# A change to a kernel

A Trainium2 kernel in Tile. Each change is traced through the code before it is run; then its result is given, and at the end why.

## The inputs

From the reference program:

~~~python
D_MODEL = 1024
BATCH = 1
SEQ = 256
DEPTH = 2
GRID_W = 64
CTX_LEN = 256
RET_HEADS = 4
RET_HD = 128
RET_W = RET_HEADS * RET_HD
RET_CHUNK = 128
RET_GN_EPS = 1e-5
NA_HEADS = 8
NA_HD = 64
NA_W = NA_HEADS * NA_HD
NA_KR_MAX = 8
NA_KC = 16
MIX_W = RET_W + NA_W
IN_W = 4 * RET_W + 3 * NA_W
RWKV_HD = 64
RWKV_HEADS = D_MODEL // RWKV_HD
DECAY_LORA = 64
AAA_LORA = 64
GATE_LORA = 160
RWKV_GN_EPS = 64e-5
FFN_HIDDEN = 2816
N_EXPERTS = 8
TOP_K = 2
EXPERT_HIDDEN = 3584
N_EVEN = (DEPTH + 1) // 2
N_ODD = DEPTH // 2
ROPE_BASE = 10000.0
NORM_EPS = 1e-6
F32 = jnp.float32
kernel_name = 'hybrid_retention_natten_rwkv7_moe_dit'
~~~

The reference program's inputs, by name, type and shape:

~~~text
x: float32 [1, 256, 1024]
c: float32 [1, 1024]
ctx: float32 [1, 256, 1024]
c_ctx: float32 [1024]
ada_w: float32 [2, 1024, 6144]
ada_b: float32 [2, 6144]
norm_mix_w: float32 [2, 1024]
norm_ffn_w: float32 [2, 1024]
ev_w_in: float32 [1, 1024, 3584]
ev_ret_decay_f: float32 [1, 4]
ev_ret_decay_b: float32 [1, 4]
ev_ret_gn_w: float32 [1, 512]
ev_na_qn_w: float32 [1, 64]
ev_na_kn_w: float32 [1, 64]
ev_na_rpb: float32 [1, 8, 15, 31]
ev_w_out: float32 [1, 1024, 1024]
ev_ffn_w13: float32 [1, 1024, 5632]
ev_ffn_w2: float32 [1, 2816, 1024]
od_mu: float32 [1, 6, 1024]
od_w_rkv: float32 [1, 3, 1024, 1024]
od_w0: float32 [1, 2, 1024]
od_w1: float32 [1, 2, 1024, 64]
od_w2: float32 [1, 2, 64, 1024]
od_a0: float32 [1, 2, 1024]
od_a1: float32 [1, 2, 1024, 64]
od_a2: float32 [1, 2, 64, 1024]
od_g1: float32 [1, 1024, 160]
od_g2: float32 [1, 160, 1024]
od_k_k: float32 [1, 1024]
od_k_a: float32 [1, 1024]
od_r_k: float32 [1, 1024]
od_ln_w: float32 [1, 1024]
od_ln_b: float32 [1, 1024]
od_w_o: float32 [1, 1024, 1024]
od_router: float32 [1, 1024, 8]
od_moe_w13: float32 [1, 8, 1024, 7168]
od_moe_w2: float32 [1, 8, 3584, 1024]
~~~

## The kernel

This version passes the check below. Parts that the changes do not touch are left out, as marked.

~~~python
from contextlib import ExitStack
import concourse.bass as bass
import concourse.tile as tile
from concourse import mybir
from concourse._compat import with_exitstack
F32 = mybir.dt.float32
F32R = mybir.dt.float32r
BF16 = mybir.dt.bfloat16
I32 = mybir.dt.int32
AF = mybir.ActivationFunctionType
ALU = mybir.AluOpType
AX = mybir.AxisListType
PSUM = bass.MemoryType.PSUM
D = 1024
KC = 8
ADA_PE = (4, 5, 6)
NTOK = 512
LAT = 256
FFC = 22
NE = 8
EH = 3584
# ... lines 22 to 28 stand in the diff
VOFF, NV = {}, 0
for _n, _w in _VCOLS:
    VOFF[_n] = NV
    NV += _w
_CCOLS = [("ident", 128), ("blkones", 128), ("iota", 128), ("tri", 128), ("mask", 256), ("reset", 512),
          ("tokcol", 8)]
COFF, NC_A = {}, 0
for _n, _w in _CCOLS:
# ... lines 37 to 43 left out
class Plan:
    def __init__(self, bufs):
        self.bufs, self.units, self.count = bufs, [], {}
        self.written, self.readers, self.users = {}, {}, {}
    def new(self, tag):
        n = self.count[tag] = self.count.get(tag, -1) + 1
        return tag, n
    def add(self, eng, cost, fn, r=(), w=(), mb=0, after=()):
# ... lines 52 to 74 left out
        after = [[] for _ in range(n)]
# ... lines 76 to 85 left out
        at, start, on = [0.0] * n, [0.0] * n, [None] * n
# ... lines 87 to 99 left out
        for _ in range(n):
# ... lines 101 to 135 left out
def body(ctx: ExitStack, tc: tile.TileContext, A, out, dbg=None):
    nc = tc.nc
    V, S, G, T = nc.vector, nc.scalar, nc.gpsimd, nc.tensor
    cp = ctx.enter_context(tc.tile_pool(name="cp", bufs=1))
    wps = ExitStack()
    wq = {}
    def open_weights(raw, w, **kw):
        wq["raw"], wq["w"] = raw, w
        wq["p"] = wps.enter_context(tc.tile_pool(name="wp", bufs=4, side="right", **kw))
    open_weights(3, 3)
    ps = ctx.enter_context(tc.tile_pool(name="ps", bufs=8, space=PSUM))
    def bank(name="bank"):
        return ps.tile([128, 512], F32, tag="bank", name=name)
# ... lines 149 to 153 left out
    sT = sp.tile([128, 2, D], F32, name="sT")
    nc.sync.dma_start(sT.rearrange("p a b -> p (a b)"),
                      bass.AP(tensor=A["cb"].tensor, offset=A["cb"].offset, ap=[[0, 128], [1, 2 * D]]))
    scol = sp.tile([128, KC, 2], F32, name="scol")
    nc.scalar.dma_start(scol, A["cbc"])
    vec = cp.tile([128, NV], F32, name="vec")
    nc.scalar.dma_start(vec, A["vec"])
    S.activation(sT, sT, AF.Silu)
    S.activation(scol, scol, AF.Silu)
    cst = cp.tile([128, NC_A], F32, name="cst")
# ... lines 164 to 166 left out
    def ccol(name, a=0, b=None):
        o = COFF[name]
        w = dict(_CCOLS)[name]
        return cst[:, o + a:o + (w if b is None else b)]
    ident = ccol("ident")
    blkones = ccol("blkones")
    ones = cp.tile([128, 128], F32, name="ones")
    V.memset(ones, 1.0)
    mhalf = cp.tile([128, 1], F32, name="mhalf")
    V.memset(mhalf, -0.5)
    eps6 = cp.tile([128, 4], F32, name="eps6")
    V.memset(eps6[:, 0:1], 1e-6)
    V.memset(eps6[:, 1:2], 1e-5)
    V.memset(eps6[:, 2:3], 64e-5)
# ... lines 181 to 194 stand in the diff
    def split(src, shape, tag, eng=None, bufs=None, pool=None, n=None):
        pool = pool or wq["p"]
        hi = pool.tile(shape, F32R, tag=tag + "h", name=tag + "h", bufs=bufs)
        lo = pool.tile(shape, F32R, tag=tag + "l", name=tag + "l", bufs=bufs)
        if n is not None:
            hi, lo = hi[:, :n], lo[:, :n]
        S.copy(hi, src)
        (eng or V).tensor_sub(lo, src, hi.bitcast(F32))
        return hi, lo
    def mm3(dst, ah, al, bh, bl, start, stop):
        T.matmul(dst, ah, bh, start=start, stop=False)
        T.matmul(dst, ah, bl, start=False, stop=False)
        T.matmul(dst, al, bh, start=False, stop=stop)
    late = []
    fill = {"ada": [], "n": -4}
    def run_late():
        if late:
            late.pop(0)()
# ... lines 213 to 215 left out
    def ws_split(raw, j, kn=KC, eng=None):
        return split(raw[:, j * kn * 128:(j + 1) * kn * 128].rearrange("p (k m) -> p k m", k=kn), [128, kn, 128], "w",
                     bufs=wq["w"], eng=eng)
    def ws_linear(blocks, rhs, n, evac, per_block=2, kn=KC, eng=None, between=None, pre=()):
# ... lines 220 to 246 left out
    mcol = {}
    for l in range(2):
        for s in range(2):
            mcol[l, s] = cp.tile([128, 48], F32, name=f"mcol{l}{s}")
    acol = {}
    def ada_block(l, b, ctx_too):
        raw = load_raw(A["ada"][l, b])
# ... lines 254 to 262 left out
    def ada_block_pe(i):
        raw = load_raw(A["adac"][i]).rearrange("p (k m) -> p k m", k=KC)
# ... lines 265 to 270 left out
        def add():
            for s in range(2):
                for j in range(2):
                    S.activation(mcol[0, s][:, c + j:c + j + 1], b[:, 2 * j + s:2 * j + s + 1], AF.Identity,
                                 bias=vcol("ada_b0", c + j))
        return add
    def rsqrt_small(a):
        G.tensor_tensor(a, a, mhalf.to_broadcast([128, a.shape[1]]), op=ALU.pow)
# ... lines 279 to 296 left out
    def norm_mod(pool, l, which, n, hf=None, ssq=None, lo_eng=None, each=None):
# ... lines 298 to 300 left out
        sh = [mcol[l, s][:, 3 * which * 8:(3 * which + 1) * 8] for s in range(ns)]
# ... lines 302 to 304 left out
        for k in range(KC):
# ... lines 306 to 309 left out
            if hf is None:
                f = pool.tile([128, NTOK], F32, tag="tmp", name="nf", bufs=5)
                dst = [f[:, s * LAT:(s + 1) * LAT] for s in range(ns)]
            else:
                dst = hf(k)
            for s in range(ns):
                S.activation(dst[s], t[:, s * LAT:(s + 1) * LAT], AF.Identity,
                             bias=sh[s][:, k:k + 1])
# ... lines 318 to 335 left out
    hp = l0.enter_context(tc.tile_pool(name="hp", bufs=1))
    with tc.tile_pool(name="st", bufs=1) as wq["rp"]:
# ... lines 338 to 350 left out
        raw = load_raw(A["w_rq"][0])
        pre = [ws_split(raw, j, eng=G) for j in range(2)]
        wq["rp"] = rp0
        hh, hl = norm_mod(hp, 0, 0, NTOK, ssq=ssq, lo_eng=lambda k: G if k % 2 else V)
    del wq["rp"]
    wq["raw"] = 3
    at = ExitStack()
# ... lines 358 to 374 left out
    def ev_rqk(which):
        def f(m, b):
            sc = 1.0 if which == 0 else 128.0 ** -0.5
# ... lines 378 to 412 left out
        two = []
        return f
    def tm_linear(name, dst, between=None):
        banks = [bank("tm") for _ in range(4)]
        for kh in range(2):
# ... lines 418 to 453 left out
        S.activation(e1, dc[0], AF.Exp, scale=lg[:, h:h + 1])
        S.activation(e2, dc[1], AF.Exp, scale=lg[:, 4 + h:5 + h])
# ... lines 456 to 463 left out
    def retention(h):
# ... lines 465 to 474 left out
        for seg in range(2):
            o = seg * LAT
            sc = bank("sc")
# ... lines 478 to 489 left out
        yb, cb2 = bank("yb"), bank("cr")
# ... lines 491 to 522 left out
        S.activation(f, yt, AF.Copy, scale=vcol("gnw", h))
# ... lines 524 to 548 left out
    def attention(hp2, hh2, seg):
# ... lines 550 to 558 left out
        if seg == 0:
            bias = w2t("bias").rearrange("p (a b) -> p a b", a=2)
# ... lines 561 to 593 left out
    def residual(l, gate, n, ssq=None):
# ... lines 595 to 609 left out
    ws_linear(wblocks("w_outa", 0, 2), lambda k: mix[k], NTOK, residual(0, 2, NTOK), per_block=4, kn=4,
              between=att_tick)
# ... lines 612 to 618 left out
    hh, hl = norm_mod(hp, 0, 1, NTOK, ssq=ssq)
# ... lines 620 to 622 left out
    for gi, gk in enumerate((8, 8, 6)):
        hid = []
# ... lines 625 to 645 left out
    pp = pa.enter_context(tc.tile_pool(name="pp", bufs=1, side="right", reuse_waits="tile"))
    open_weights(3, 4, reuse_waits="tile")
    NP, NG = 2, 4
# ... lines 649 to 680 left out
    def mixed(s, k, n, tag, bufs, pool, eng=None):
# ... lines 682 to 689 left out
    def k_outer(ap, s, nm, n):
        raw = load_raw(ap, nm * 1024)
        ws = [split(raw[:, j * 1024:(j + 1) * 1024].rearrange("p (k m) -> p k m", k=KC), [128, KC, 128], "w",
# ... lines 693 to 710 left out
        S.activation(kr, b, AF.Copy, scale=vcol("k_k", m))
# ... lines 712 to 724 left out
        raw = load_raw(A["wk"][b])
# ... lines 726 to 731 left out
        V.scalar_tensor_tensor(x2, x2, 0.5, hv[k], op0=ALU.mult, op1=ALU.subtract)
# ... lines 733 to 738 left out
    late.extend([ev_later(m, kb[m]) for m in range(4)])
# ... lines 740 to 749 left out
    rts = [xs[1][:, p] for p in range(KC)]
# ... lines 751 to 762 left out
    open_weights(2, 2, reuse_waits="tile")
    rw = ExitStack()
    rw.enter_context(tc.manual_schedule())
    gp_ = rw.enter_context(tc.tile_pool(name="gp", bufs=1, reuse_waits="tile"))
    bs, pr = ExitStack(), ExitStack()
    rp = pr.enter_context(tc.tile_pool(name="rp", bufs=1, reuse_waits="tile"))
    pools = {}
    SPLIT = ("wh", "wl", "ogh", "ogl", "wah", "wal", "wbh", "wbl", "hth", "htl")
    M = gp_.tile([128, 2, 8, NP, CH], F32, name="M")
# ... lines 772 to 775 left out
    og = xs[1]
    MAP = dict(lo=("rp", [128, 2, NTOK], 1), lo2=("rp", [128, 2, 128], 2), sa=("rp", [128, 2, NTOK], 2), Y=("rp", [128, 2, NTOK], 2), Lc=("rp", [128, NTOK], 2),
# ... lines 778 to 783 left out
               UV=("bp", [128, 2, 4, 2, 128], 2), Sd=("bp", [128, NP * 64], 3), rec=("bp", [128, 2, W_LAT + 128], 3), X=("bp", [128, NP * 128], 2),
# ... lines 785 to 790 left out
               hth=("ro", [128, 2, D], 1), htl=("ro", [128, 2, D], 1), rw=("gp", [128, 5, 2, NE], 1),
               rs=("gp", [128, 4, 2], 1), sel=("ro", [128, 2, NE], 1), gate=("ro", [128, 2, NE], 1),
               rank=("ro", [128, 2, NE], 1), cnt=("ro", [128, NE + 1], 1),
# ... lines 794 to 798 left out
    slots = {}
    VG = {"DVE": V, "POOL": G}
    either = lambda c: {"DVE": c, "POOL": 2 * c}
    SAME = {"hth": "Yo0", "htl": "ro0"}
    def t(b):
        pool, shape, n = MAP[b[0]]
        k = b[0], b[1] % n
        if k not in slots:
            pl = {"rp": rp, "gp": gp_, "wp": wq["p"], "ps": ps}.get(pool) or pools[pool]
            slots[k] = pl.tile(shape, F32R if b[0] in SPLIT else F32, tag="bank" if pool == "ps" else SAME.get(b[0], f"{b[0]}{k[1]}"),
                               name=f"{b[0]}{k[1]}", **({} if pool == "ps" else {"bufs": 1}))
        return slots[k]
    def values(g):
        raw = new("raw")
        u("SP", .1, lambda: nc.sync.dma_start(t(raw), A["wv"][g]), w=[raw], mb=1)
        wh, wl = [new("wh"), new("wh")], [new("wl"), new("wl")]
        for i in range(2):
            src = lambda i=i: t(raw)[:, i * 1024:(i + 1) * 1024].rearrange("p (k m) -> p k m", k=4)
# ... lines 817 to 839 left out
    def decays(i, d):
# ... lines 841 to 849 left out
        for j in range(2):
# ... lines 851 to 853 left out
            u("ACT", .6, lambda j=j, b=b: S.activation(t(sa)[:, j], t(b), AF.Tanh, scale=.5,
                                                       bias=hb[:, j * 16 + z * 8 + p:j * 16 + z * 8 + p + 1]), w=[b, (*sa, j)])
# ... lines 856 to 861 left out
        u("DVE", .62, lambda: V.tensor_tensor_scan(t(Lc), ccol("reset"), t(sa)[:, 0], 0.0, op0=ALU.mult, op1=ALU.add),
          r=[sg], w=[Lc])
        for j, x in enumerate((X0, al)):
            u("ACT", .6, lambda j=j, x=x: S.activation(t(X0) if j == 0 else t(sa)[:, 1], t(sa)[:, 1], AF.Identity,
                                                       scale=bka[:, j, p:p + 1], bias=bka[:, 2 + j, p:p + 1]),
# ... lines 867 to 895 left out
        u(either(.35), 0, lambda e: VG[e].tensor_mul(Rv(XR), rts[p], t(PR)), r=[PR, ("rts", p)], w=[(*XR, "R")])
# ... lines 897 to 905 left out
            u("DVE", .4, lambda: V.scalar_tensor_tensor(t(bon), t(bon), vcol("r_k", p), rts[p], op0=ALU.mult,
                                                        op1=ALU.mult), r=[("rts", p)], w=[(*bon, 0), (*bon, 1)])
    def products(i, d):
# ... lines 909 to 919 left out
        dst = lambda: t(Lt)[:, :, pl] if z == 0 else t(Ld)[:, 1, :, pl]
        di = (*Lt, pl) if z == 0 else (*Ld, 1, pl)
        dis = [(*di, q) for q in range(3)]
        for h in range(2):
            b = new("bp3")
            bv = lambda b=b: t(b).rearrange("p (c a t) -> p c a t", c=4, a=2)
# ... lines 926 to 933 left out
            u("DVE", .35, lambda h=h, bv=bv: V.tensor_mul(XAv(XR)[HR[1 - h], 0:4, h], bv()[HR[1 - h], :, 0],
                                                         mk(0, HR[1 - h], 4)), w=[b, (*XR, 1 - h, h, 0)])
            u("DVE", .35, lambda h=h, bv=bv: V.tensor_mul(t(SK)[:, :, h], bv()[:, :, 1], mk(1, slice(0, 128), 4)),
              w=[b, (*SK, h)])
# ... lines 938 to 950 left out
                u("DVE", .35, lambda h=h, v=v: V.tensor_mul(XAv(XR)[HR[1 - h], 4:8, h], v()[HR[1 - h]],
                                                           mk(0, HR[1 - h], 4)), w=[b, (*XR, 1 - h, h, 1)])
# ... lines 953 to 992 left out
    def solve(g):
# ... lines 994 to 1012 left out
            u({"DVE": c, "POOL": 2 * c}, 0, lambda e, n=n, s=s, tv=tv: VG[e].tensor_mul(
                tv(), t(un)[:, s + 1:, s:s + 1].to_broadcast([128, n, s + 1]),
                t(um)[:, s:s + 1, :s + 1].to_broadcast([128, n, s + 1])), r=[un, um], w=[ut])
            u({"DVE": c, "POOL": 2 * c}, 0, lambda e, s=s, tv=tv: VG[e].tensor_add(t(um)[:, s + 1:, :s + 1], t(um)[:, s + 1:, :s + 1], tv()), r=[ut],
              w=[um])
# ... lines 1018 to 1027 left out
        for z in range(2):
            b = new("bg")
            def first(z=z, b=b):
# ... lines 1031 to 1041 left out
            b2 = new("bg")
            def second(z=z, b2=b2):
                for c in range(8):
                    for pl in range(NP):
                        o = (c * NP + pl) * 32
                        for h in range(2):
                            rhs = Mt[r2[h], 0, c, pl, 32:64] if z == 0 else M[r1[h], 1, c, pl, 0:32]
                            T.matmul(t(b2)[rb[z][h], o:o + 32], t(wt)[ra[z][h], o:o + 32], rhs, start=True, stop=True)
            u("PE", 1.05, second, r=[*ms, ("Mt", 0), ("Mt", 1), (*wt, z)], w=[b2])
            def back(z=z, b2=b2):
                for h in range(2):
                    dst = cl(Mt[r1[h], 0])[:, :, 32:64] if z == 0 else cl(M[r2[h], 1])[:, :, 0:32]
# ... lines 1054 to 1066 left out
    both = lambda a, h: a[HR[h]].rearrange("p (z a g i) -> p z a g i", z=2, a=NP, g=2)[:, :, :, h]
    z2 = lambda a: a.rearrange("p (z a) -> p z a", z=2)
    YO = ("Yo", 0)
    def recurrence(g):
# ... lines 1071 to 1073 left out
        def load_v(seg):
            UV = UVs[seg] = new("UV")
# ... lines 1076 to 1080 left out
        for n in range(8):
# ... lines 1082 to 1113 left out
            yb = new("by") if seg == 0 else None
            for z in range(2):
                oi, nx = ([(*UVs[1 - k // 4], "own", k, z, h) for h in range(2)] if k < 8 else None for k in (n, n + 1))
                src = [(*rec, z), *[(*UV, "V", z, h) for h in range(2)], *oi]
# ... lines 1118 to 1181 left out
            if seg == 0:
                for z in range(2):
                    def take_y(z=z, yb=yb, n=n, ci=ci):
                        q = HR[ci[z] % 2]
                        yv = t(YO)[q, ci[z] // 2, gp].rearrange("p a h i -> p h a i")
                        src = t(yb)[q, :256].rearrange("p (h a i) -> p h a i", h=2, a=NP)
# ... lines 1188 to 1198 left out
    def readout(g):
# ... lines 1200 to 1213 left out
        def gate():
# ... lines 1215 to 1228 left out
        ys = lambda k: t(YO)[:, k, gp].rearrange("p a h i -> p (a h) i")
        mk = lambda j, k: t(mu)[:, j, k].rearrange("p a h -> p (a h)")
        for k in range(2):
            u("DVE", .35, lambda k=k: V.tensor_reduce(mk(0, k), ys(k), axis=AX.X, op=ALU.add),
              r=[("Yc", g, 2 * k), ("Yc", g, 2 * k + 1)], w=[(*mu, 0)])
        u("DVE", .08, lambda: V.tensor_scalar(fl(t(mu)[:, 0]), fl(t(mu)[:, 0]), 1.0 / 64, None, op0=ALU.mult), w=[(*mu, 0)])
        for k in range(2):
            u("DVE", .35, lambda k=k: V.tensor_sub(
                t4(yn)[:, k].rearrange("p a h i -> p (a h) i"), ys(k),
                mk(0, k).rearrange("p (a b) -> p a b", b=1).to_broadcast([128, n8, 64])), r=[(*mu, 0)], w=[yn])
        u("ACT", .52, lambda: S.activation(y3(t4(y2)), y3(t4(yn)), AF.Square), r=[yn], w=[y2])
        u("DVE", .62, lambda: V.tensor_reduce(fl(t(mu)[:, 1]), y3(t4(y2)), axis=AX.X, op=ALU.add), r=[y2], w=[(*mu, 1)])
        u("DVE", .08, lambda: V.tensor_scalar(fl(t(mu)[:, 2]), fl(t(mu)[:, 1]), 1.0 / 64, 64e-5, op0=ALU.mult, op1=ALU.add),
          r=[(*mu, 1)], w=[(*mu, 2)])
        u("POOL", 1.6, lambda: rsqrt_small(fl(t(mu)[:, 2])), w=[(*mu, 2)])
        u("DVE", .62, lambda: V.tensor_mul(
            yw(t4(yn)), yw(t4(yn)), t(lnt)[:, 0].rearrange("p b h i -> p (b h i)").rearrange(
                "p (a w) -> p a w", a=1).to_broadcast([128, 2, W])), r=[lnt, y2], w=[yn])
        u("DVE", .62, lambda: V.tensor_mul(y3(t4(yn)), y3(t4(yn)), col(t(mu)[:, 2])), r=[(*mu, 2)], w=[yn])
        for k in range(2):
            def add(k=k):
                yv = t4(yn)[:, k].rearrange("p a h i -> p h a i")
                V.tensor_add(yv, yv, t(vt)[:, k])
            u("DVE", .35, add, r=[(*vt, k)], w=[yn])
        tb = new("by")
        def turn():
            for pl in range(NP):
                for k in range(2):
                    o = pl * LAT + k * 128
                    T.transpose(t(tb)[:, o:o + 128], t4(yn)[:, k, pl].rearrange("p h i -> p (h i)"), ident)
        u("PE", .8, turn, r=[yn], w=[tb])
        u("DVE", .62, lambda: V.tensor_mul(og[:, gp].rearrange("p a t -> p (a t)"), t(tb), tg(gs)), r=[gs],
          w=[tb, *[("rts", p) for p in range(g * NP, g * NP + NP)]])
    ts = ExitStack()
    ogi = {}
    x0 = xs[0]
    al = q1.tile([128, 8], F32, name="acol_moe")
    mod_cols(1, 0, 1, al)
    sh = mcol[1, 0][:, 24:32]
    rt = q1.tile([128, KC, NE], F32, name="rt")
# ... lines 1269 to 1275 stand in the diff
        h, l = ogi[p] = new("ogh"), new("ogl")
        u("ACT", .3, lambda: S.copy(t(h), og[:, p]), r=[TP, ("rts", p)], w=[h])
        u(either(.35), 0, lambda e: VG[e].tensor_sub(t(l), og[:, p], t(h).bitcast(F32)), r=[("rts", p), h], w=[l])
    def cut_rest():
        pr.close()
        pools["tp"] = ts.enter_context(tc.tile_pool(name="tp", bufs=1, reuse_waits="tile"))
    def tail():
        wb, wbl, LD = new("wbh"), new("wbl"), new("Ld")
        def split_to(hi, lo, src, h, l, c, r):
            u("ACT", c * .85, lambda: S.copy(hi(), src()), r=r, w=[h])
            u(either(c), 0, lambda e: VG[e].tensor_sub(lo(), src(), hi().bitcast(F32)), r=[*r, h], w=[l])
        def residual_add(m, b):
            u("DVE", .35, lambda: V.scalar_tensor_tensor(x0[:, m], t(b)[:, :LAT], mcol[1, 0][:, 16 + m:17 + m], x0[:, m],
                                                         op0=ALU.mult, op1=ALU.add), w=[b, ("x", m)])
        rwt, rs = new("rw"), new("rs")
        b0 = new("bg")
        def shift():
            for k in range(KC):
                T.matmul(t(b0)[:, :NE], sh[:, k:k + 1].to_broadcast([128, 128]), rt[:, k], start=(k == 0), stop=(k == KC - 1))
        u("PE", 1.8, shift, r=[TP], w=[b0])
        u("ACT", .1, lambda: S.copy(shl, t(b0)[:, :NE]), w=[b0, ("shl",)])
        for j in range(4):
            for i in range(2):
# ... lines 1299 to 1301 left out
                u("SP", .1, lambda j=j, i=i, tw=tw: nc.sync.dma_start(tw().rearrange("p k c -> p (k c)"),
# ... lines 1303 to 1314 left out
        yb = [new("bxu"), new("bxu"), new("bsn"), new("bsn")]
        lg, ssa, UN = new("by"), new("ssa"), new("un")
        tu = lambda a: t(a) if a[0] == "ssa" else t(UN).rearrange("p a b -> p (a b)")[:, a[2] * LAT:(a[2] + 1) * LAT]
        for m in range(KC):
            b = new("bp3")
            def rest(m=m, b=b):
                for k in range(2):
                    mm3(t(b)[:, :LAT], t(wb)[:, m, k], t(wbl)[:, m, k], t(ogi[6 + k][0]), t(ogi[6 + k][1]), k == 0, k == 1)
# ... lines 1323 to 1325 left out
            u("ACT", .3, lambda m=m, yx=yx: S.activation(tu(yx), x0[:, m], AF.Copy, scale=al[:, m:m + 1]), r=[("x", m)],
              w=[yx])
            u("ACT", .3, lambda m=m, sq=sq: S.activation(tu(sq), x0[:, m], AF.Square), r=[("x", m)], w=[sq])
            if m:
                u(either(.35), 0, lambda e, sq=sq: VG[e].tensor_add(t(ssa), t(ssa), tu(sq)), r=[sq], w=[ssa])
            def turn(m=m, yx=yx):
                for k in range(2):
                    T.transpose(t(yb[2 * k + m // 4])[:, m % 4 * 128:m % 4 * 128 + 128], tu(yx)[:, k * 128:k * 128 + 128],
                                ident)
            def logits(m=m, yx=yx):
                for k in range(2):
                    T.matmul(t(lg)[:, k * NE:k * NE + NE], tu(yx)[:, k * 128:k * 128 + 128], rt[:, m],
                             start=m == k == 0, stop=m == KC - 1 and k == 1)
# ... lines 1339 to 1353 stand in the diff
                T.matmul(t(sb)[:, k:k + 1], t(ssa)[:, k * 128:k * 128 + 128], ones[:, 0:1], start=True, stop=True)
        u("PE", .43, sums, r=[ssa], w=[sb])
        rv = lambda i: t(rs)[:, i]
        u("DVE", .08, lambda: V.tensor_scalar(rv(0), t(sb)[:, 0:2], 1.0 / D, 1e-6, op0=ALU.mult, op1=ALU.add), w=[sb, (*rs, 0)])
        u("POOL", .8, lambda: rsqrt_small(rv(0)), w=[(*rs, 0)])
        hth, htl = new("hth"), new("htl")
        sel, gate, rank, cnt = (new(n) for n in ("sel", "gate", "rank", "cnt"))
        for k in range(2):
            for half in range(2):
                b, c = yb[2 * k + half], slice(half * 512, half * 512 + 512)
                u("ACT", .5, lambda k=k, b=b, c=c: S.activation(t(hth)[:, k, c], t(b), AF.Copy, scale=t(rs)[:, 0, k:k + 1]),
                  r=[(*rs, 0)], w=[b, (*hth, k, half)])
                u("DVE", .65, lambda k=k, b=b, c=c: V.scalar_tensor_tensor(
                    t(htl)[:, k, c], t(b), t(rs)[:, 0, k:k + 1], t(hth)[:, k, c].bitcast(F32), op0=ALU.mult,
                    op1=ALU.subtract), r=[(*rs, 0), (*hth, k, half)] + ([sel] if k else []), w=[b, (*htl, k, half)])
        rw_ = lambda i: t(rwt)[:, i]
        more, same = (*UN, 0), new("ut")
        mv = lambda i: tu(more).rearrange("p (k e i f) -> p k e i f", k=2, e=NE, i=2)[:, :, :, i]
        sv = lambda: t(same)[:, :128].rearrange("p (k e f) -> p k e f", k=2, e=NE)
        def pairs(i):
            a = rw_(0).rearrange("p k (e f) -> p k e f", f=1) if i else rw_(0).rearrange("p k (f e) -> p k f e", f=1)
            return a.to_broadcast([128, 2, NE, NE])
        lows = low.rearrange("p (k e) f -> p k e f", k=1).to_broadcast([128, 2, NE, NE])
        for k in range(2):
            u("DVE", .09, lambda k=k: V.scalar_tensor_tensor(
                rw_(0)[:, k], t(lg)[:, k * NE:k * NE + NE], t(rs)[:, 0, k:k + 1], shl, op0=ALU.mult, op1=ALU.add),
              r=[("shl",), (*rs, 0)], w=[lg, (*rwt, 0)])
        u("DVE", .2, lambda: V.tensor_tensor(sv(), pairs(0), pairs(1), op=ALU.is_equal), r=[(*rwt, 0)], w=[same])
        u("DVE", .2, lambda: V.tensor_tensor(mv(0), pairs(0), pairs(1), op=ALU.is_gt), r=[(*rwt, 0)], w=[(*more, 0)])
        u("DVE", .2, lambda: V.tensor_mul(mv(1), sv(), lows), r=[same], w=[(*more, 1)])
        u("DVE", .35, lambda: V.tensor_reduce(rw_(1).rearrange("p k e -> p (k e)"), tu(more).rearrange(
            "p (a b) -> p a b", b=2 * NE), axis=AX.X, op=ALU.add), r=[(*more, 0), (*more, 1)], w=[(*rwt, 1)])
        rb, ib = new("bg"), new("wt")
        before = lambda i: t(ib).bitcast(BF16)[:, i * 128:i * 128 + 128]
        selb = lambda i: t(ib).bitcast(BF16)[:, 256 + i * NE:256 + i * NE + NE]
        u("POOL", .3, lambda: G.tensor_copy(before(0), ccol("tri")), r=[TP], w=[(*ib, 0)])
        u("POOL", .3, lambda: G.tensor_copy(before(1), ones), r=[TP], w=[(*ib, 1)])
        def ranks():
            for k in range(3):
                for v in range(min(k + 1, 2)):
                    T.matmul(t(rb)[:, k * NE:k * NE + NE], before(v != k), selb(v), start=(v == 0),
                             stop=(v == min(k, 1)))
        chosen = lambda dst: V.tensor_scalar(dst, rw_(1).rearrange("p k e -> p (k e)"), 1.5, None, op0=ALU.is_lt)
        u("DVE", .08, lambda: chosen(t(ib).bitcast(BF16)[:, 256:256 + 2 * NE]), r=[(*rwt, 1)], w=[(*ib, 2)])
        u("DVE", .08, lambda: chosen(t(sel).rearrange("p k e -> p (k e)")), r=[(*rwt, 1)], w=[sel])
        u("PE", .5, ranks, r=[(*ib, i) for i in range(3)], w=[rb])
# ... lines 1400 to 1406 stand in the diff
            u(eng, .09, fn, r=r, w=[*R, *w])
        small(lambda: V.tensor_reduce(rv(1), rw_(0), axis=AX.X, op=ALU.max), r=[(*rwt, 0)])
        small(lambda: V.tensor_sub(rw_(2), rw_(0), b3(rv(1))), r=[(*rwt, 0)])
        small(lambda: S.activation(rw_(3), rw_(2), AF.Exp), "ACT")
        small(lambda: V.tensor_mul(rw_(4), rw_(3), t(sel)), r=[sel])
        small(lambda: V.tensor_reduce(rv(2), rw_(4), axis=AX.X, op=ALU.add))
# ... lines 1413 to 1430 stand in the diff
        pools["ro"] = wps.enter_context(tc.tile_pool(name="ro", bufs=1, side="right", reuse_waits="tile"))
        pools["bp"] = bs.enter_context(tc.tile_pool(name="bp", bufs=1, side="right", reuse_waits="tile"))
        for b in ("lnt", "vt"):
            t((b, 0))
        for i in range(3):
            for h in range(2):
                G.memset(t(("rec", i))[HR[1 - h], :, O_R + h * 128:O_R + h * 128 + 128], 0.0)
# ... lines 1438 to 1441 left out
    ds = [{} for _ in pieces]
# ... lines 1443 to 1451 left out
        solve(g)
        recurrence(g)
        readout(g)
    pieces_done = [("dr", g, z, pl, k) for g in range(NG) for z in range(2) for pl in range(NP) for k in range(4)]
    u(None, 0, cut_rest, r=pieces_done + [("coef", p) for p in range(KC)] + [("dv", g, q) for g in range(NG) for q in range(4)],
      w=[TP])
    for p in range(KC):
# ... lines 1459 to 1611 stand in the diff
    wps.close()
def _consts():
    import numpy as np
    f = np.float32
    p = np.arange(128)
    ca = np.zeros((128, NC_A), f)
    def put(name, a):
        ca[:, COFF[name]:COFF[name] + a.shape[1]] = a
    put("ident", np.eye(128, dtype=f))
    put("blkones", ((p[:, None] // 64) == (p[None] // 64)).astype(f))
    put("iota", np.broadcast_to(np.arange(128, dtype=f), (128, 128)))
# ... lines 1623 to 1629 left out
    def putb(name, a):
        cb[:, BOFF[name]:BOFF[name] + a.shape[1]] = a
    perm = np.zeros((128, 128), f)
    for i in range(128):
        base, r = i // 64 * 64, i % 64
        if r < 32:
            perm[base + r + 32, i] = -1.0
# ... lines 1637 to 1653 left out
def prep(inp):
# ... lines 1655 to 1666 left out
    two = lambda v: np.concatenate([v, v])[:, None]
    bc = lambda v: np.broadcast_to(v, (128, 4))
    o["lower"] = C(np.broadcast_to((np.arange(NE)[None] < np.arange(NE)[:, None]).astype(f).reshape(NE * NE), (128, NE * NE)))
    parts = [col(g["ada_b"][0]), col(g["ada_b"][1]), col(g["norm_mix_w"][0]), col(g["norm_mix_w"][1]),
# ... lines 1671 to 1675 left out
    def ws(w, pb=2):
# ... lines 1677 to 1699 left out
    bias = g["ev_na_rpb"][0][:, np.clip(ro, 0, 14), np.clip(co, 0, 30)]
    bias = np.where(ok[None], bias, f(-1e30)).astype(f, copy=False)
# ... lines 1702 to 1714 left out
    m13 = g["od_moe_w13"][0].reshape(NE, 2, 4, 128, 2, 14, 256)
# ... lines 1716 to 1718 left out
def kernel(**inputs):
# ... lines 1720 to 1724 left out
    A = {n: nc.dram_tensor("in_" + n, a.shape, mybir.dt.from_np(a.dtype), kind="ExternalInput").ap()
# ... lines 1726 to 1730 left out
    got = np.asarray(r.results[0]["out_0"])
    return np.ascontiguousarray(got.transpose(2, 1, 0).reshape(1, LAT, D))
~~~

## The check

Each version is built for the chip and then run in the instruction-level simulator with its race detector on. The run must end, and the outputs must be finite and agree with the reference within bounds. A version can fail by a data race, a semaphore race, a deadlock, NaN or inf, wrong values, a read of memory that it has not written, or a refusal by the build. The simulator fills memory that was never written with NaN and refuses most reads of bytes that still belong to an earlier tile. Tile gives a tile its slot at its first write; tiles of one tag take their slots in the order in which the code first writes them, while other ready work may be reordered; a deadlock over slots is found when the kernel is built.

## Change 1, to the kernel above

~~~diff
--- before.py
+++ after.py
@@ -22,7 +22,7 @@
 CH = 64
 DECAY_C = 0.6065306597126334
 LN2 = 0.6931471805599453
-RAWS, RAWS2 = 8, 1
+RAWS, RAWS2, RAWS3 = 8, 6, 1
 _VCOLS = [("ada_b0", 48), ("ada_b1", 48), ("nmw0", 8), ("nmw1", 8), ("nfw0", 8), ("nfw1", 8),
           ("gnw", 4), ("qnw", 1), ("knw", 1), ("mu", 48), ("w0", 16), ("a0", 16), ("k_k", 8), ("k_a", 8),
           ("r_k", 8), ("decf", 4), ("decb", 4)]
@@ -181,14 +181,6 @@
     V.memset(eps6[:, 3:4], 8.0 * LN2)
     xs = [cp.tile([128, KC, LAT], F32, name="xl"), cp.tile([128, KC, LAT], F32, name="xc")]
     def load_raw(ap, n=2048):
-        if wq.get("early"):
-            return wq["early"].pop(0)
-        if RAWS2 and "n" in wq:
-            wq["n"] = (wq["n"] + 1) % (RAWS + RAWS2)
-            if wq["n"] >= RAWS:
-                raw = wq["p"].tile([128, 2048], F32, tag="raw2", name="raw2", bufs=RAWS2)
-                nc.sync.dma_start(raw[:, :n], ap)
-                return raw
         raw = wq.get("rp", wq["p"]).tile([128, 2048], F32, tag="raw", name="raw", bufs=wq["raw"])
         nc.sync.dma_start(raw[:, :n], ap)
         return raw
@@ -1269,7 +1261,7 @@
     nc.scalar.dma_start(rt, A["router"])
     low = q1.tile([128, NE, NE], F32, name="low")
     nc.scalar.dma_start(low.rearrange("p e f -> p (e f)"), A["lower"])
-    cnti = cp.tile([128, 1], I32, name="cnti")
+    cnti = cp.tile([128, NE + 1], I32, name="cnti")
     shl = q1.tile([128, NE], F32, name="shl")
     TP = ("tp",)
     def og_parts(p):
@@ -1339,15 +1331,6 @@
             u("PE", .25, turn, r=[yx], w=[yb[m // 4], yb[2 + m // 4]])
             u("PE", .43, logits, r=[yx], w=[lg])
         u(None, 0, open_expert_weights, after=[k for k, v in MAP.items() if v[0] == "tp"], w=[("wp",)])
-        for i in range(2 * 2):
-            def part(i=i):
-                return early[i // 2][:, i % 2 * 1024:i % 2 * 1024 + 1024].rearrange("p (k m) -> p k m", k=2)
-            def high(i=i, part=part):
-                cut.append([wq["p"].tile([128, 2, 512], F32R, tag="w" + n, name="w" + n, bufs=wq["w"]) for n in "hl"])
-                S.copy(cut[i][0], part())
-            u("ACT", .95, high, r=[("early", i // 2), ("wp",)], w=[("cuth", i), ("cut",)])
-            u("DVE", 1.1, lambda i=i, part=part: V.tensor_sub(cut[i][1], part(), cut[i][0].bitcast(F32)), r=[("cuth", i)],
-              w=[("cutl", i)])
         sb = new("bg")
         def sums():
             for k in range(2):
@@ -1400,7 +1383,7 @@
         u("DVE", .09, lambda: V.tensor_copy(t(rank).rearrange("p t e -> p (t e)"), t(rb)[:, :2 * NE]), w=[rb, rank])
         u("DVE", .09, lambda: V.tensor_copy(t(cnt)[:, :NE], t(rb)[:, 2 * NE:3 * NE]), w=[rb, cnt])
         u("DVE", .09, lambda: V.tensor_reduce(t(cnt)[:, NE:], t(cnt)[:, :NE], axis=AX.X, op=ALU.max), w=[cnt])
-        u("DVE", .09, lambda: V.tensor_copy(cnti, t(cnt)[:, NE:]), w=[cnt])
+        u("DVE", .09, lambda: V.tensor_copy(cnti, t(cnt)), w=[cnt])
         b3 = lambda a: a.rearrange("p (a b) -> p a b", b=1).to_broadcast([128, 2, NE])
         R = [(*rs, 1)]
         def small(fn, eng="DVE", r=(), w=()):
@@ -1413,18 +1396,29 @@
         small(lambda: V.reciprocal(rv(3), rv(2)))
         small(lambda: V.tensor_mul(t(gate), rw_(4), b3(rv(3))), w=[gate])
         got.extend(t_ for t_ in (hth, htl, sel, gate, rank))
-    got, early, cut = [], {}, []
+    got = []
     MQ = ("mq",)
-    first = []
-    for j in range(4):
-        first += [A["m13"][0, j, kh] for kh in range(2)] + ([A["m2"][0, j - 1]] if j else [])
+    PAIRS = 7
+    order = []
+    for n in range(NE * PAIRS + 1):
+        if n < NE * PAIRS:
+            e, j = n // PAIRS, n % PAIRS * 2
+            order += [A["m13"][e, j + c, kh] for kh in range(2) for c in range(2)]
+        if n:
+            e, j = (n - 1) // PAIRS, (n - 1) % PAIRS * 2
+            order += [A["m2"][e, j + c] for c in range(2)]
+    ring, RING = [], RAWS + 1 + RAWS2 + RAWS3
+    def ring_load(i):
+        nc.sync.dma_start(ring[i % RING], order[i % len(order)])
     def to_experts():
         bs.close()
-        wq["rp"] = wps.enter_context(tc.tile_pool(name="wr", bufs=1, side="right", reuse_waits="tile"))
-        wq["raw"], wq["n"] = RAWS, -1
+        pool = wps.enter_context(tc.tile_pool(name="wr", bufs=1, side="right", reuse_waits="tile"))
+        ring.extend(pool.tile([128, 2048], F32, name=f"ring{i}") for i in range(RAWS))
     def open_expert_weights():
         ts.close()
-        wq["p"], wq["w"] = wps.enter_context(tc.tile_pool(name="wp", bufs=4, side="right", reuse_waits="tile")), 6
+        ring.append(og.rearrange("p k t -> p (k t)"))
+        pool = wps.enter_context(tc.tile_pool(name="ws", bufs=1, side="right", reuse_waits="tile"))
+        ring.extend(pool.tile([128, 2048], F32, name=f"ring{RAWS + 1 + i}") for i in range(RAWS2))
     def switch():
         wps.close()
         pa.close()
@@ -1459,153 +1453,195 @@
         og_parts(p)
     u(None, 0, to_experts, w=[MQ],
       after=[k for k, v in MAP.items() if v[0] == "bp"])
-    def early_load(i):
-        early[i] = load_raw(first[i])
-    def last_early():
-        early[RAWS] = og.rearrange("p k t -> p (k t)")
-        nc.sync.dma_start(early[RAWS], first[RAWS])
-    load_early = lambda a, b, r: [u("SP", .1, lambda i=i: early_load(i), r=r, w=[("early", i)], mb=1) for i in range(a, b)]
-    load_early(0, 8, [MQ])
+    load_early = lambda a, b, r, w=(): [u("SP", .1, lambda i=i: ring_load(i), r=r, w=[("early", i), *w], mb=1) for i in range(a, b)]
+    load_early(0, RAWS, [MQ])
     tail()
-    u("SP", .1, last_early, r=[("early", RAWS - 1)], w=[("early", RAWS), *[("rts", p) for p in range(KC)]], mb=1)
+    load_early(RAWS, RAWS + 1, [("wp",)], [("rts", p) for p in range(KC)])
+    load_early(RAWS + 1, RAWS + 1 + RAWS2, [("wp",)])
     pl_.run()
     rw.close()
     l1.close()
-    wq["early"] = [early[i] for i in range(RAWS + 1)]
     me = ExitStack()
+    me.enter_context(tc.manual_schedule())
     mp = me.enter_context(tc.tile_pool(name="mp", bufs=1))
     hth, htl, sel, gate, rank = (t(x) for x in got)
+    done = RAWS + 1 + RAWS2
+    assert RING == done + RAWS3
+    ring.extend(mp.tile([128, 2048], F32, name=f"ring{done + i}") for i in range(RAWS3))
+    for i in range(RAWS3):
+        ring_load(done + i)
+    NP_ = NE * PAIRS
+    HALF = [slice(0, 64), slice(64, 128)]
+    gu = [[bank("gu0"), bank("gu1")], [bank("gv")]]
+    hT = [bank("hT0"), bank("hT1")]
+    ye = [bank("ye0"), bank("ye1")]
+    misc = bank("misc")
+    xg0 = [mp.tile([128, KC, 4, 64], F32, name=f"xg0{i}") for i in range(2)]
+    xg1 = [mp.tile([128, KC, 64], F32, name=f"xg1{i}") for i in range(2)]
+    oh0 = mp.tile([128, 2, 4, 64], F32R, name="oh0")
+    ohd = [mp.tile([128, 2, 2, 64], F32R, name=f"ohd{i}") for i in range(2)]
+    ohT = [[mp.tile([128, LAT], F32R, name=f"ohT{b}{i}") for i in range(2)] for b in range(2)]
+    gsl = [[mp.tile([128, 1], F32, name=f"gsl{b}{i}") for i in range(2)] for b in range(2)]
+    es = [[mp.tile([128, 256], F32, name=f"es{b}{i}") for i in range(2)] for b in range(2)]
+    hid = [[mp.tile([128, 2, 128], F32, name=f"hid{b}{i}") for i in range(2)] for b in range(2)]
+    ysp = [[mp.tile([128, 512], F32R, name=f"ys{b}{k}") for k in range(2)] for b in range(2)]
+    more = [None] * NE
     def experts(blk):
+        first = 128 * blk
         if blk:
-            V.tensor_scalar(rank, rank, float(-128 * blk), None, op0=ALU.add)
-        prepped, ybs, gus, hid = {}, {}, {}, {}
-        def gather(e, first=False):
-            oh = mp.tile([128, 2, 2, 128], F32R, tag="oh", name="oh", bufs=1)
+            V.tensor_scalar(rank, rank, float(-first), None, op0=ALU.add)
+        def slots(dst, t, e, b):
+            V.tensor_scalar(dst, ccol("iota", b * 64, b * 64 + 64).rearrange("p (a s) -> p a s", a=1).to_broadcast(
+                [128, dst.shape[1], 64]), rank[:, t, e:e + 1], sel[:, t, e:e + 1], op0=ALU.is_equal, op1=ALU.mult)
+        def rows_of(dst, oh, n, q):
+            for k in range(2):
+                m = 2 * q + k
+                for i in range(2):
+                    for t in range(2):
+                        T.matmul(dst[:, k * n:(k + 1) * n], (hth, htl)[i][:, t, m * 128:(m + 1) * 128], oh(t),
+                                 start=(i == t == 0), stop=(i == t == 1))
+        def gather0(half):
+            x = xg0[half]
+            for e in range(4):
+                for t in range(2):
+                    slots(oh0[:, t, e:e + 1], t, 4 * half + e, 0)
+            for q in range(4):
+                b = (misc, hT[1])[q % 2] if not half else misc
+                rows_of(b, lambda t: oh0[:, t].rearrange("p e s -> p (e s)"), 256, q)
+                for k in range(2):
+                    m, src = 2 * q + k, b[:, k * 256:(k + 1) * 256]
+                    dst = x[:, m].rearrange("p e s -> p (e s)")
+                    if k:
+                        S.activation(dst, src, AF.Identity, bias=sh[:, m:m + 1])
+                    else:
+                        V.tensor_scalar(dst, src, sh[:, m:m + 1], None, op0=ALU.add)
+                yield
+        def gather1(e):
+            oh = ohd[1]
             for t in range(2):
-                for x in range(2):
-                    V.tensor_scalar(oh[:, t, x], ccol("iota"), rank[:, t, e + x:e + x + 1], sel[:, t, e + x:e + x + 1],
-                                    op0=ALU.is_equal, op1=ALU.mult)
-            if first:
-                for i in range(len(cut), 6):
-                    src = early[i // 2][:, i % 2 * 1024:i % 2 * 1024 + 1024].rearrange("p (k m) -> p k m", k=2)
-                    h, l = (wq["p"].tile([128, 2, 512], F32R, tag="w" + n, name="w" + n, bufs=wq["w"]) for n in "hl")
-                    S.copy(h, src)
-                    tc.keep_in_program_order(V.tensor_sub(l, src, h.bitcast(F32)))
-                    cut.append((h, l))
-            xg = [[mp.tile([128, KC, 128], F32R, tag="xg", name="xg", bufs=6) for _ in range(2)] for _ in range(2)]
-            banks = {}
-            order = [(i, q) for q in range(4) for i in range(2)]
-            for i, q in order:
-                if not i:
-                    banks[q] = bank("xg")
+                slots(oh[:, t], t, e, 1)
+            for q in range(4):
+                rows_of(misc[:, q * 128:(q + 1) * 128], lambda t: oh[:, t, 0], 64, q)
+            V.tensor_tensor(xg1[e % 2], misc.rearrange("p (k s) -> p k s", k=KC),
+                            sh.rearrange("p (k s) -> p k s", s=1).to_broadcast([128, KC, 64]), op=ALU.add)
+        def prepare(e, b):
+            oh = ohd[b]
+            ohf = oh.bitcast(F32)
+            if not b:
+                for t in range(2):
+                    slots(oh[:, t], t, e, 0)
+            v = lambda t: ohf[:, t].rearrange("p c s -> p (c s)")
+            for t in range(2):
+                T.transpose(misc[:, t * 128:(t + 1) * 128], v(t), ident)
+            for t in range(2):
+                T.matmul(misc[:, 256:257], v(t), gate[:, t, e:e + 1], start=(t == 0), stop=(t == 1))
+            S.copy(ohT[b][e % 2], misc[:, :LAT])
+            V.tensor_copy(gsl[b][e % 2], misc[:, 256:257])
+        def slot_of(n):
+            return (0 if n == 0 else 4 + 6 * (n - 1)), 8 + 6 * n if n < NP_ - 1 else 4 + 6 * n
+        def raw(i):
+            return ring[(base + i) % RING]
+        def up(n, b):
+            e = n // PAIRS
+            g = gu[b][n % len(gu[b])]
+            w = slot_of(n)[0]
+            x = xg0[e // 4][:, :, e % 4] if b == 0 else xg1[e % 2]
+            for k in range(KC):
+                for c in range(2):
+                    T.matmul(g[HALF[c]], x[:, k], raw(w + k // 4 * 2 + c)[:, k % 4 * 512:k % 4 * 512 + 512], start=(k == 0),
+                             stop=(k == KC - 1))
+            s = es[b][n % 2]
+            S.activation(s, g[:, :256], AF.Silu)
+            V.tensor_mul(s, s, g[:, 256:])
+        def turn(n, b):
+            s, h = es[b][n % 2], hid[b][n % 2]
+            for i in range(2):
+                T.transpose(hT[b][:, i * 128:(i + 1) * 128], s[:, i * 128:(i + 1) * 128], ident)
+            S.copy(h.rearrange("p a s -> p (a s)"), hT[b][:, :256])
+        def down(n, b):
+            e, j = n // PAIRS, n % PAIRS
+            h, y = hid[b][n % 2], ye[b]
+            w = slot_of(n)[1]
+            for c in range(2):
+                for i in range(2):
+                    for o in range(2):
+                        T.matmul(y[HALF[o]], h[:, i, c * 64:c * 64 + 64],
+                                 raw(w + c)[:, i * 1024 + o * 512:i * 1024 + o * 512 + 512], start=(j == c == i == 0),
+                                 stop=(j == PAIRS - 1 and c == i == 1))
+            if j == PAIRS - 1:
+                g = gsl[b][e % 2]
+                S.activation(ysp[b][0], y, AF.Copy, scale=g)
+                V.scalar_tensor_tensor(ysp[b][1], y, g, ysp[b][0].bitcast(F32), op0=ALU.mult, op1=ALU.subtract)
+        def scatter(e, b, q, last=False):
+            dst = (misc, hT[1], gu[0][0], gu[1][0])[q] if last else misc
+            for i in range(2):
+                m = q + 4 * i
                 for k in range(2):
-                    for t in range(2):
-                        T.matmul(banks[q][:, k * 256:k * 256 + 256],
-                                 (hth, htl)[i][:, t, (2 * q + k) * 128:(2 * q + k + 1) * 128],
-                                 oh[:, t].rearrange("p x s -> p (x s)"), start=(i == k == t == 0), stop=(i == k == t == 1))
-                if i:
-                    v = banks[q].rearrange("p (k x s) -> p k x s", k=2, x=2)
-                    kx = [(2 * q + k, k, x) for k in range(2) for x in range(2)]
-                    for m, k, x in kx:
-                        S.activation(xg[x][0][:, m], v[:, k, x], AF.Identity, bias=sh[:, m:m + 1])
-                    for m, k, x in kx:
-                        V.scalar_tensor_tensor(xg[x][1][:, m], v[:, k, x], sh[:, m:m + 1], xg[x][0][:, m].bitcast(F32),
-                                               op0=ALU.add, op1=ALU.subtract)
-                    yield
-            b, b2 = bank("ohT"), bank("gsl")
-            ohf = oh.bitcast(F32)
-            for x in range(2):
-                for t in range(2):
-                    T.transpose(b[:, x * LAT + t * 128:x * LAT + t * 128 + 128], ohf[:, t, x], ident)
-                for t in range(2):
-                    T.matmul(b2[:, x:x + 1], ohf[:, t, x], gate[:, t, e + x:e + x + 1], start=(t == 0), stop=(t == 1))
-            ohT = mp.tile([128, 2, LAT], F32R, tag="ohT", name="ohT", bufs=2)
-            S.copy(ohT.rearrange("p x t -> p (x t)"), b)
-            gsl = mp.tile([128, 2], F32, tag="gsl", name="gsl", bufs=2)
-            S.copy(gsl, b2[:, :2])
-            for x in range(2):
-                prepped[e + x] = (*xg[x], ohT[:, x], gsl[:, x:x + 1])
-        def up(e, j, between=None):
-            xh, xl = prepped[e][:2]
-            b = bank("gu")
-            for kh in range(2):
-                raw = load_raw(A["m13"][e, j, kh])
-                for kq in range(2):
-                    h, l = cut.pop(0) if cut else split(raw[:, kq * 1024:(kq + 1) * 1024].rearrange(
-                        "p (k m) -> p k m", k=2), [128, 2, 512], "w", bufs=wq["w"])
-                    for k2 in range(2):
-                        k = kh * 4 + kq * 2 + k2
-                        mm3(b, xh[:, k], xl[:, k], h[:, k2], l[:, k2], k == 0, k == KC - 1)
-                if between and not kh:
-                    between()
-            s = mp.tile([128, 256], F32, tag="es", name="es", bufs=3)
-            S.activation(s, b[:, :256], AF.Silu)
-            V.tensor_mul(s, s, b[:, 256:])
-            gus[e, j] = s
-        def turn(e, j):
-            s = gus.pop((e, j))
-            b = bank("hT")
+                    T.matmul(dst[:, i * LAT:(i + 1) * LAT], ysp[b][k][HALF[i], q * 128:(q + 1) * 128], ohT[b][e % 2][HALF[i]],
+                             start=(k == 0), stop=(k == 1))
             for i in range(2):
-                T.transpose(b[:, i * 128:(i + 1) * 128], s[:, i * 128:(i + 1) * 128], ident)
-            hidh = mp.tile([128, 2, 128], F32R, tag="hidh", name="hidh", bufs=3)
-            hidl = mp.tile([128, 2, 128], F32R, tag="hidl", name="hidl", bufs=3)
-            bv = b[:, :256].rearrange("p (a b) -> p a b", a=2)
-            S.copy(hidh, bv)
-            V.tensor_sub(hidl, bv, hidh.bitcast(F32))
-            hid[e, j] = hidh, hidl
-        def down(e, j):
-            hidh, hidl = hid.pop((e, j))
-            if j == 0:
-                ybs[e] = [bank("ye"), bank("ye")]
-            yb = ybs[e]
-            raw, hl = load_raw(A["m2"][e, j]), []
-            for i in range(2):
-                h, l = split(raw[:, i * 1024:(i + 1) * 1024].rearrange("p (k m) -> p k m", k=2),
-                             [128, 2, 512], "w", bufs=wq["w"])
-                hl.append((h, l))
-            for i, n in ([(i, n) for i in range(2) for n in range(2)] if (e, j) != (NE - 1, 13) else
-                         [(i, n) for n in range(2) for i in range(2)]):
-                mm3(yb[n], hidh[:, i], hidl[:, i], hl[i][0][:, n], hl[i][1][:, n], j == 0 and i == 0, j == 13 and i == 1)
-            if j == 13:
-                yh, yl = (mp.tile([128, D], F32R, tag=n, name=n, bufs=1) for n in ("yh", "yl"))
-                g = prepped[e][3]
-                for n in range(2):
-                    c = slice(n * 512, n * 512 + 512)
-                    S.activation(yh[:, c], yb[n], AF.Copy, scale=g)
-                    V.scalar_tensor_tensor(yl[:, c], yb[n], g, yh[:, c].bitcast(F32), op0=ALU.mult, op1=ALU.subtract)
-                ybs[e] = yh, yl
-        def scatter(e):
-            ys, ohT = ybs.pop(e), prepped[e][2]
+                m = q + 4 * i
+                V.scalar_tensor_tensor(x0[:, m], dst[:, i * LAT:(i + 1) * LAT], mcol[1, 0][:, 40 + m:41 + m], x0[:, m],
+                                       op0=ALU.mult, op1=ALU.add)
+        base = blk * len(order)
+        if blk:
+            for i in range(RING):
+                ring_load(base + i)
+        loaded = RING
+        def second(e):
+            return tc.If(more[e] > first + 64)
+        for _ in gather0(0):
+            pass
+        parts = iter(())
+        up(0, 0)
+        for e in range(NE):
+            more[e] = nc.values_load(cnti[0:1, e:e + 1], min_val=0, max_val=256)
+        with second(0):
+            gather1(0)
+            up(0, 1)
+        for n in range(NP_):
+            e, j = n // PAIRS, n % PAIRS
+            if n + 1 < NP_:
+                up(n + 1, 0)
+            turn(n, 0)
+            if j == 2:
+                prepare(e, 0)
+            down(n, 0)
+            with second(e):
+                if j < PAIRS - 1:
+                    up(n + 1, 1)
+                turn(n, 1)
+                if j == 2:
+                    prepare(e, 1)
+                down(n, 1)
+            if j == PAIRS - 1 and n + 1 < NP_:
+                with second(e + 1):
+                    up(n + 1, 1)
+            for _ in range(6):
+                if loaded < len(order):
+                    ring_load(base + loaded)
+                    loaded += 1
+            if e:
+                if j < 4:
+                    scatter(e - 1, 0, j)
+                if j == 4:
+                    with second(e - 1):
+                        for q in range(4):
+                            scatter(e - 1, 1, q)
+            if n == 2 * PAIRS:
+                parts = gather0(1)
+            next(parts, None)
+            if j == PAIRS - 2 and e + 1 < NE:
+                with second(e + 1):
+                    gather1(e + 1)
+        with second(NE - 1):
             for q in range(4):
-                b = bank("sc")
-                for i in range(2):
-                    m = 2 * q + i
-                    for k in range(2):
-                        T.matmul(b[:, i * LAT:(i + 1) * LAT], ys[k][:, m * 128:(m + 1) * 128], ohT, start=(k == 0),
-                                 stop=(k == 1))
-                for m in (2 * q, 2 * q + 1):
-                    V.scalar_tensor_tensor(x0[:, m], b[:, m % 2 * LAT:m % 2 * LAT + LAT], mcol[1, 0][:, 40 + m:41 + m],
-                                           x0[:, m], op0=ALU.mult, op1=ALU.add)
-                if e == NE - 1:
-                    nc.sync.dma_start(out[:, 2 * q:2 * q + 2], x0[:, 2 * q:2 * q + 2])
-                yield
-        steps = [(e, j) for e in range(NE) for j in range(14)]
-        parts = iter(list(gather(0, blk == 0)))
-        up(0, 0)
-        for n, (e, j) in enumerate(steps):
-            if n + 1 < len(steps):
-                up(*steps[n + 1], between=lambda: turn(e, j))
-            else:
-                turn(e, j)
-            down(e, j)
-            if j == 5 and e % 2 and e + 1 < NE:
-                parts = gather(e + 1)
-            if j == 1 and e:
-                parts = scatter(e - 1)
-            next(parts, None)
-        list(scatter(NE - 1))
+                scatter(NE - 1, 1, q)
+        for q in range(4):
+            scatter(NE - 1, 0, q, True)
+            nc.sync.dma_start(out[:, q:q + 5:4], x0[:, q:q + 5:4])
     experts(0)
-    cv = nc.values_load(cnti[0:1, 0:1], min_val=0, max_val=256)
+    cv = nc.values_load(cnti[0:1, NE:NE + 1], min_val=0, max_val=256)
     with tc.If(cv > 128):
         experts(1)
     me.close()
~~~

### Trace

1. Hunks in order.
- Constants: `RAWS, RAWS2, RAWS3 = 8, 6, 1`.
- `load_raw`: the "early" and "raw2" branches go.
- `cnti` grows to `[128, NE + 1]` and receives all of `t(cnt)`.
- The `cut` splits in `tail` go.
- New `order` list, a `ring` of 16 buffers, `ring_load`; pools "wr" (8 tiles), "ws" (6 tiles), `og` as slot 8.
- Early loads 0..14 in the plan; load 15 in "mp".
- Expert section under `tc.manual_schedule()`: eight banks held (`gu0, gu1, gv, hT0, hT1, ye0, ye1, misc`), fp32 matmuls on partition halves, `tc.If` blocks, a new output DMA.

2. Counts. `t(cnt)[:, :NE]` and `t(cnt)[:, NE:]` are both written before `V.tensor_copy(cnti, t(cnt))`; shapes are 9 and 9. `cv` reads column `NE`, the maximum. Consistent.

3. Ring arithmetic. `RING = 8+1+6+1 = 16`, `done = 15`, so the assert holds. `order` has 56·4 + 56·2 = 336 = 21·16 entries. Positions: up(0) 0-3, up(1) 4-7, down(0) 8-9, up(2) 10-13, down(1) 14-15. `slot_of(1) = (4, 14)`, `slot_of(2)[0] = 10`. For n = 55, up is at 4+324 = 328..331, down(54) at 8+324 = 332, down(55) at 4+330 = 334..335. All match.

4. Is a slot overwritten before its reader? At the end of n = 0, loads 16..21 replace entries 0..5. Entries 0-3 were read by up(0,0) and up(0,1). Entries 4-5 belong to up(1): up(1,0) and, with j = 0 < 6, `up(n + 1, 1)` both precede the loads. At n = 1, loads 22..27 replace 6..11, read by up(1), down(0), up(2). In general trip n replaces 6n..6n+5, and up(n+1) holds 4+6n..7+6n. At j = 6, `with second(e + 1): up(n + 1, 1)` stands before the load loop. Trip n needs entries up to 9+6n, and 16+6n are loaded. Loading ends at n = 53. The ring is sound in program order.

5. Pool lifetimes. `ring.append(og...)` runs in `open_expert_weights`; loads 8..14 read `("wp",)`, and load 8 also writes the `("rts", p)` keys. Whether the "wp" unit follows `MQ`, which fixes the append order, depends on `Plan`, whose lines are left out. Index 8 exists once both have run.

6. SBUF size per partition in "mp": ring 8 KiB, `xg0` 16, `xg1` 4, `oh0` 2, `ohd` 2, `ohT` 4, `es` 4, `hid` 4, `ysp` 8, about 52 KiB. "ws" is 48 KiB against the former 6·2·4 + 8 = 56. The old "mp" held about 24+4+4+3+6+8 = 49 KiB. The sum is nearly unchanged. PSUM: eight live tiles of tag "bank" with `bufs=8`, which fits if the plan's banks are released after their last use.

7. `gather0`. `slots` writes `oh0[:, t, e]` for all 8 pieces. Each k group starts at `i == t == 0` in disjoint columns and finishes before the next `start`, so the clearing of bits harms no open group. Full 128 partitions are used. `gather0(1)` at n = 14 writes `xg0[1]` over four trips, well before up(28,0) at n = 27. Written before read.

8. `up`. `x[:, k]` is [128, 64] stationary; the output `g[HALF[c]]` is 64 partitions × 512. Groups c = 0 and c = 1 interleave in one bank but in quadrants 0-1 and 2-3. The Trainium skill, "PSUM — Partial Sum Buffer", states that groups in different quadrants of a bank are independent and that different column tiles may share a bank. Both halves start at k = 0. `down` has the same form with `start=(j == c == i == 0)` for both o. Layout: `h[:, i, c*64:...]` is hidden block i of chunk c, matching `raw(w + c)` rows i. Closed by those flags.

9. `prepare(e, 1)`. `gather1` writes `ohd[1][:, t]` with both copies (`dst.shape[1]` = 2), at j = 5 of expert e−1, after prepare(e−1, 1) at j = 2. Same condition `more[e] > first + 64` guards writer and reader. `gsl` and `ohT` alternate on e % 2, and the scatter of e−1 reads the other copy. `ysp[b]` is rewritten at j = 6, after the scatters at j ≤ 4. Ordered correctly.

10. `misc` readers on two engines: `S.copy(ohT..., misc[:, :LAT])` and `V.tensor_copy(gsl..., misc[:, 256:257])` share a tile, so Tile serialises different engines on a bank.

11. `scatter`. For i = 0 the operands are `ysp[b][k][HALF[0], ...]` and `ohT[...][HALF[0]]`, K = 64 at partitions 0-63; for i = 1 they start at partition 64. Are these different row tiles? The Trainium skill, "TensorE: Matmul & The Clock Gate", states that the row position follows the operands' start partition and that matmuls in distinct row groups run concurrently. So i = 0 is row tile 0 and i = 1 is row tile 64. Both write `dst`, one bank: columns 0..255 and 256..511, all 128 partitions, hence the same quadrants. The second matmul of i = 0 (k = 1) is followed directly on TensorE by the first of i = 1; the readers come in a later loop. The regions are disjoint, so no data dependency joins them, and Tile gives two TensorE instructions queue order only, which does not cover different row tiles. "PSUM — Partial Sum Buffer" states that different row tiles may not access one bank at once and that software must synchronise them. No wait stands between them. The old scatter used K = 128 for both. This is a bank conflict, first at n = 7, `scatter(0, 0, 0)` into `misc`, outside any `If`.

12. Earlier refusals? The float32r operands `ysp`, `ohT` keep a 128-partition output; the half-partition outputs use plain fp32. Operands of each matmul start on the same partition. The `scalar_tensor_tensor` has one PSUM input. How the builder treats accumulation in `ye[1]` across separate `If` blocks is not in the printed lines.

13. Output. `out[:, q:q + 5:4]` selects q and q+4, the two m of `scatter(NE - 1, 0, q, True)`. Its banks are full tiles of 512 columns. In block 1 `rank` is shifted by −128 and the ring reloads from `base % 16 = 0`. Values agree.

14. Weighing. Ring, flags and indices close. The one fault traced is step 11: two row tiles writing one bank back to back with nothing but queue order, on every run from n = 7. A refusal at build is possible but no printed line shows one. The forecast is a data race, a PSUM bank conflict in `scatter`.

Verdict before the run: it fails with a data race (chance of passing: 17 in 100).

### Result

The version failed with a data race.

~~~text
PsumBankConflict: PSUM bank conflict (core 0): PE WRITE(misc_11203) and the earlier PE WRITE(misc_11203) both use PSUM bank 0, partitions 0-31, and nothing orders them: the earlier instruction is PE instruction #6126 and engine PE is only synchronized with PE instructions through #6124. PSUM collision: two Tensor Engine matmuls from different row tiles (stationary operands at SBUF partitions 0 and 64, tiling mode 64x128) write the same PSUM bank quadrant (partitions 0-127 and 0-127) without ordering. The PE array runs different row tiles of one tiling mode concurrently; on trn2 this is NRT error 1004 (PSUM_COLLISION) at 4 or more fp32 columns per matmul and silently wrong sums at 1-2 columns.
Prior Instruction I-12039 :  PE Matmult out=[dt.float32@misc_11203_set:[[512, 128], [1, 256]]] in=[dt.float32r@ohT00_11211_set:[[256, 64], [1, 256]], dt.float32r@ys01_11228_set:[[512, 64], [1, 128]]] start_tensor_calc=False stop_tensor_calc=True tile_size=(64, 128) tile_position=(0, 0) 
Current Instruction I-12040 :  PE Matmult out=[dt.float32@misc_11203_set+256:[[512, 128], [1, 256]]] in=[dt.float32r@ohT00_11211_set+16384:[[256, 64], [1, 256]], dt.float32r@ys00_11227_set+32768:[[512, 64], [1, 128]]] start_tensor_calc=True stop_tensor_calc=False tile_size=(64, 128) tile_position=(64, 0) 
~~~

## Trying a fix

Step 11 found it: I-12039 (`ys01`, position (0, 0)) is the k = 1 matmul of i = 0, I-12040 (`ys00`, +32768 = 64·512, position (64, 0)) the first of i = 1. A repair can order the row tiles in every `scatter` or give them different banks; interleaving the reads supplies the order without another bank.

~~~diff
--- before.py
+++ after.py
@@ -1578,9 +1578,7 @@
                 m = q + 4 * i
                 for k in range(2):
-                    T.matmul(dst[:, i * LAT:(i + 1) * LAT], ysp[b][k][HALF[i], q * 128:(q + 1) * 128], ohT[b][e % 2][HALF[i]],
+                    T.matmul(dst[:, :LAT], ysp[b][k][HALF[i], q * 128:(q + 1) * 128], ohT[b][e % 2][HALF[i]],
                              start=(k == 0), stop=(k == 1))
-            for i in range(2):
-                m = q + 4 * i
-                V.scalar_tensor_tensor(x0[:, m], dst[:, i * LAT:(i + 1) * LAT], mcol[1, 0][:, 40 + m:41 + m], x0[:, m],
+                V.scalar_tensor_tensor(x0[:, m], dst[:, :LAT], mcol[1, 0][:, 40 + m:41 + m], x0[:, m],
                                        op0=ALU.mult, op1=ALU.add)
         base = blk * len(order)
~~~

VectorE now reads columns 0..255 after the two matmuls of i = 0, and i = 1 overwrites those same columns, so TensorE must wait for that read, which waited for the earlier row tile. The next q and every later user of `misc` are ordered the same way. No memory is added. The main risk is a fault that the conflict hid, in the later `If` blocks or the second half of `gather0`; no printed line shows one. Chance of passing: 71 in 100.

The patched version passed the check.

The run confirms that the conflict is gone, and no second fault showed on the paths that the inputs take; the patched version was not run on a chip. The patch cures the fault, since TensorE now waits for VectorE between the row tiles. It gives up their overlap. One `scatter` serves all calls. The forecast's "The next q" being ordered holds only without `last`; with it, each q has another bank.

## Why change 1 failed

The rule comes from the Trainium skill, "PSUM — Partial Sum Buffer": different row tiles may not access one bank at once, disjoint columns included, and software must synchronise them. The old scatter read all 128 partitions of `ys[k]` and `ohT`, so it used a single row tile. A chip would meet the fault too: the same page reports error 1004 at four or more fp32 columns, and these matmuls write 256.

The trace in hindsight. Step 11 decided it: it named the cause, the bank and the adjacent pair. One false number is in step 6: the old `oh` tile, `[128, 2, 2, 128]` with `bufs=1`, takes 2 KiB per partition, not 4, so the old "mp" held about 47 KiB, not 49. Step 4's "trip n replaces 6n..6n+5" stops at n = 53, where only loads 334 and 335 remain, replacing 318 and 319. The result settles the doubt in step 12, since the build accepted the kernel, and the bank count in step 6. The patched version changes only `scatter`, so ring, flags and indices hold in the simulator on the paths that the check's inputs take. Step 5 rested on the left-out `Plan` lines, and step 6's SBUF comparison was an estimate without a total.

To carry over. When a change makes matmuls read operands from different start partitions (K = 64 at 0 and at 64), list the PSUM bank and quadrants each one writes. Different row tiles of one tiling mode need different banks, different quadrants or an order between their writes, even when their columns are disjoint. An explicit wait gives that order, and so does a dependency that Tile turns into a wait, such as the VectorE read in the patch.
